# A change to a kernel

A Trainium2 kernel in Tile. Each change is traced through the code before it is run; then its result is given, and at the end why.

## The inputs

From the reference program:

~~~python
D_MODEL = 1024
BATCH = 1
SEQ = 512
DEPTH = 1
HEAD_DIM = 64
MIX_WIDTH = D_MODEL
ATTN_WIDTH = MIX_WIDTH // 2
FOURIER_WIDTH = MIX_WIDTH - ATTN_WIDTH
N_FOURIER_GROUPS = FOURIER_WIDTH // HEAD_DIM
N_Q_HEADS = ATTN_WIDTH // HEAD_DIM
Q_PER_KV = 4
N_KV_HEADS = N_Q_HEADS // Q_PER_KV
KV_WIDTH = N_KV_HEADS * HEAD_DIM
IN_PROJ_WIDTH = FOURIER_WIDTH + ATTN_WIDTH + 2 * KV_WIDTH
WINDOW = 128
BLOCK = 128
N_BUCKETS = 32
MAX_DISTANCE = 128
N_EXPERTS = 16
CAPACITY_FACTOR = 2
D_EXPERT = 1024
N_ADA = 6
EPS = 1e-6
DEPTH_2 = 2
BLOCK_Q = 128
NORM_EPS = 1e-6
MLA_HEADS = 8
MLA_Q_RANK = 256
MLA_KV_RANK = 128
MLA_NOPE = 64
MLA_ROPE = 32
MLA_V = 64
ROPE_BASE = 10000.0
DIFF_HEADS = 4
DIFF_QK = 64
DIFF_V = 2 * DIFF_QK
DIL_CONFIGS = ((128, 1), (512, 4), (2048, 16))
DIL_GROUPS = len(DIL_CONFIGS)
DIL_HEADS_PER_GROUP = 4
SB_HEADS = 4
D_FF = 2816
CONV_WIDTH = 3
EVEN_IN = sum(EVEN_SPLITS)
EVEN_OUT = MLA_HEADS * MLA_V + DIFF_HEADS * DIFF_V
SB_QKV = SB_HEADS * HEAD_DIM
def setup_inputs(seed=0):
    out = dict(first_inputs(seed))
    for name, value in second_inputs(seed + 1).items():
        if name != "x":
            out[name + "_2"] = value
    return out
def setup_inputs(seed=0):
    import zlib
    import numpy as np
    out = dict(_drawn_inputs(seed))
    spreads = {}
    factors = {'norm_mix_g': 8.0,
     'norm_ffn_g': 5.161,
     'b_fourier': 2.827,
     'q_norm_g': 8.0,
     'k_norm_g': 8.0,
     'sink': 8.0,
     'ev_cq_g_2': 6.716,
     'ev_ckv_g_2': 3.635,
     'ev_lam_k2_2': 34.176,
     'ffn_conv_b_2': 16.749,
     'ev_lam_q1_2': 8.0,
     'ev_lam_k1_2': 8.0,
     'ev_lam_q2_2': 5.296,
     'ev_subln_g_2': 8.0,
     'ev_post_g_2': 6.221,
     'od_pre_g_2': 5.303,
     'od_post_g_2': 6.708,
     'ffn_pre_g_2': 3.275,
     'ffn_post_g_2': 4.685}
    for name, (base, spread) in spreads.items():
        noise = np.random.default_rng([zlib.crc32(name.encode()), seed]).standard_normal(out[name].shape)
        drawn = base * np.exp(spread * noise) if base else spread * noise
        out[name] = __import__('jax').numpy.asarray(drawn.astype(out[name].dtype))
    for name, factor in factors.items():
        out[name] = (out[name] * factor).astype(out[name].dtype)
    return out
~~~

## The kernel

This version passes the check below. Parts that the changes do not touch are left out, as marked.

~~~python
import math
from contextlib import ExitStack
import numpy as np
import concourse.bass as bass
import concourse.tile as tile
from concourse import mybir
F32 = mybir.dt.float32
F32R = mybir.dt.float32r
BF16 = mybir.dt.bfloat16
I32 = mybir.dt.int32
U32 = mybir.dt.uint32
AF = mybir.ActivationFunctionType
OP = mybir.AluOpType
AX = mybir.AxisListType
PSUM = bass.MemoryType.PSUM
DRAM = bass.MemoryType.DRAM
S = 512
D = 1024
EPS = 1e-6
NEG = -1e30
NE = 16
CAP = 64
DFF = 2816
# ... lines 24 to 30 stand in the diff
NFIRST = 4
GROUPS = {1: (0, 1), 3: (2, 3), 5: (4, 5), 6: (6,), 7: (7,)}
FILL = (0, 2, 2, 3, 3, 2, 2, 2, 0, 0, 0)
ODD = ("v0 v1 d0 d0 d0 d0 d0 d0 d0 d0 s0 d1 s0 d1 s0 d1 d0 d1 d1 s0 d1 s1 s0 d1 d1 s1 d1 s1 s1 s1").split()
def _s(w, cols):
    k = w.shape[0] // 128
    return w[:, cols].reshape(k, 128, -1, 128).transpose(1, 2, 0, 3).reshape(128, -1)
def _m(w, k0, kn, n0, nn):
    return w[k0 * 128:(k0 + kn) * 128, n0:n0 + nn].reshape(kn, 128, nn).transpose(1, 0, 2).reshape(128, -1)
def _moe_order():
    o = [("g", 0), ("u", 0)]
    for e in range(NE):
        if e + 1 < NE:
            o.append(("g", e + 1))
        o.append(("d", e))
        if e + 1 < NE:
# ... lines 47 to 49 left out
def weight_chunks(phase):
# ... lines 51 to 53 left out
    if phase == "A":
# ... lines 55 to 73 left out
        for j in range(2):
            add("u", 2048, lambda z, j=j: _s(z["w_in"][0], slice(j * 256, j * 256 + 256)))
# ... lines 76 to 78 left out
        orow = np.array(list(range(512)) + [512 + (kv * 4 + r) * 64 + d for r in range(4) for kv in range(2)
                                            for d in range(64)])
        for half in range(2):
            for h in range(2):
                add("o", 2048, lambda z, h=h, half=half: _m(z["w_out"][0][orow], 4 * h, 4, half * 512, 512))
                if half:
# ... lines 85 to 90 left out
    if phase == "C":
# ... lines 92 to 94 left out
        for j in range(4):
            cols = np.array(list(range(416 + j * 128, 544 + j * 128)) + list(range(928 + j * 128, 1056 + j * 128)))
# ... lines 97 to 99 left out
        uq = np.array([h * 96 + c for h in range(8) for c in (list(range(96)) + list(range(80, 96)) + list(range(64, 80)))])
# ... lines 101 to 104 left out
        for half in range(2):
            for h in range(2):
                add("o", 2048, lambda z, h=h, half=half: _m(z["ev_w_out_2"][0], 4 * h, 4, half * 512, 512))
    if phase in "DF":
        l = "DF".index(phase)
        for a, b in SEGS:
            for j in range(a, b):
                cols = np.array(list(range(j * 128, j * 128 + 128)) + list(range(DFF + j * 128, DFF + j * 128 + 128)))
                add("up", 2048, lambda z, cols=cols, l=l: _s(z["ffn_w_up_2"][l], cols))
            for half in range(2):
                for k0 in range(a, b, 4):
                    kn = min(4, b - k0)
                    add("down", kn * 512,
                        lambda z, k0=k0, kn=kn, half=half, l=l: _m(z["ffn_w_down_2"][l], k0, kn, half * 512, 512))
    if phase == "E":
        w = "od_w_in_2"
        def qk(q0, k0):
            cols = np.array(list(range(q0, q0 + 128)) + list(range(k0, k0 + 128)))
            add("qk", 2048, lambda z, cols=cols: _s(z[w][0], cols))
        seen = set()
        for st in ODD:
# ... lines 126 to 130 left out
            elif st not in seen:
                seen.add(st)
                if st[0] == "s":
                    qk(2304 + i * 128, 2560 + i * 128)
                else:
                    for g in range(3):
                        qk(g * 256 + i * 128, 768 + g * 256 + i * 128)
        for half in range(2):
            add("o", 2048, lambda z, half=half: _m(z["od_w_out_2"][0], 0, 4, half * 512, 512))
# ... lines 140 to 171 left out
def constants():
# ... lines 173 to 189 left out
    half, mexact = 16, 8
    n = np.abs(rel)
    nf = np.maximum(n, 1).astype(f)
    large = mexact + (np.log(nf / f(mexact)) / f(math.log(128 / mexact)) * f(half - mexact)).astype(np.int32)
    large = np.minimum(large, half - 1)
    bucket = np.where(rel > 0, half, 0) + np.where(n < mexact, n, large)
# ... lines 196 to 221 left out
    pm = np.zeros((128, 4, 4, 128))
    for i in range(4):
        for q in range(128):
            pm[q, i, q % 4, 32 * i + q // 4] = 1.0
    c["perm"] = pm.reshape(128, -1)
    c["permt"] = pm.transpose(3, 1, 2, 0).reshape(128, -1)
    c["iota"] = np.broadcast_to(np.arange(512, dtype=f), (128, 512))
    return {n: np.ascontiguousarray(v, dtype=f) for n, v in c.items()}
class Kernel:
    def __init__(self, tc, ap, out, ctx, phases="ABCDEF", taps=None):
# ... lines 232 to 234 left out
        self.chunks = [(ph, n, w) for ph in phases for n, w, _ in weight_chunks(ph)]
# ... lines 236 to 243 left out
        self.sp = pool("sp", 4)
        self.nrm = pool("nrm", 2)
        self.ps = pool("ps", 1, space=PSUM)
# ... lines 247 to 271 left out
        return self.ps.tile([128, 512], F32, name="mm", tag="mm", bufs=4)
    def tp(self):
        return self.ps.tile([128, 512], F32, name="tp", tag="tp", bufs=2)
    def av(self):
        return self.ps.tile([128, 512], F32, name="av", tag="av", bufs=2)
# ... lines 277 to 330 left out
        mm(ps, a[0], b[0], start=start, stop=False)
        mm(ps, a[0], b[1], start=False, stop=False)
        mm(ps, a[1], b[0], start=False, stop=stop)
    def split(self, hi, lo, src):
        self.nc.scalar.copy(hi, src)
        self.nc.vector.tensor_tensor(lo, src, hi.bitcast(F32), op=OP.subtract)
    def rstd(self, ssq, n, dim, add=None):
        nc, sp = self.nc, self.sp
        v, y, t = (sp.tile([128, n], F32, name="rs_" + a, tag=f"rs_{a}{n}", bufs=4 if n < 8 else 1) for a in "vyt")
        add = self.eps if add is None else add
        nc.scalar.activation(y, ssq, AF.Ln, scale=1.0 / dim, bias=add)
        nc.vector.tensor_scalar(v, ssq, 1.0 / dim, add, op0=OP.mult, op1=OP.add)
        nc.scalar.activation(y, y, AF.Exp, scale=-0.5)
# ... lines 344 to 365 left out
    def transpose_split(self, rows, c, hT, bank=None, diag=None):
# ... lines 367 to 389 left out
        nc, sp = self.nc, self.sp
# ... lines 391 to 394 left out
        self.nc.scalar.activation(v, ssq, AF.Identity, scale=1.0 / D, bias=self.eps)
# ... lines 396 to 398 left out
    def proj_s(self, hT, w, ps, kn=8):
# ... lines 400 to 406 left out
    def proj_m(self, lhs, name, chunks, tot, cols, evac, residue=False, banks=None, tail=0, fill=None, hook=None, scale=None, lag=1):
# ... lines 408 to 442 left out
    def pool(self, es, name, bufs=1, **k):
        return es.enter_context(self.tc.tile_pool(name=name, bufs=bufs, reuse_waits="tile", **k))
    def phase_a(self, moe, pre):
        nc, tc, sp = self.nc, self.tc, self.sp
        with ExitStack() as es:
# ... lines 448 to 458 left out
            rows = {"g1": g1, "g2": moe.tile([128, D], F32, name="row_g2")}
# ... lines 460 to 559 left out
            pm = self.av()
# ... lines 561 to 568 left out
            pm = self.av()
# ... lines 570 to 576 left out
            def second(i):
                if i == 0:
                    accs = [sums(3), sums(1)]
                    pm = self.mm()
# ... lines 581 to 594 left out
            qz = p.tile([128, 4, 2, 512], F32, name="qz")
            nc.gpsimd.memset(qz[64:, :, 0, :], 0.0)
            nc.gpsimd.memset(qz[:64, :, 1, :], 0.0)
            kT = p.tile([128, 512], F32, name="kT")
# ... lines 599 to 667 left out
                es_ = sp.tile([128, 8], F32, name="es", bufs=2)
# ... lines 669 to 712 left out
            def ahead(n):
                for _ in range(n):
                    self.fetch(next(late), self.pre, NPRE)
            ahead(2)
            o0 = self.pos
            def after(ci):
                self.fetch(o0 + 2 + ci + ci * FILL[9], self.wp, 2)
                if ci == 1:
                    ahead(NPRE - 2)
            px = self.pool(es, "a_x")
# ... lines 723 to 725 left out
            for half in range(2):
                sl = slice(half * 512, half * 512 + 512)
                def evac(c, ps):
                    nc.vector.tensor_tensor(self.x[:, c, sl], self.x[:, c, sl], ps, op=OP.add)
                    if half:
# ... lines 731 to 733 left out
                self.proj_m(yT, "o", 2, 8, 512, evac, tail=4 * half, scale=g1[:, sl], fill=(lambda i: fill(FILL[9 + i], self.tp)) if half else after)
    def t5_bias(self, p, tmp):
# ... lines 736 to 740 left out
        ps = self.tp()
        self.pin(nc.tensor.matmul(ps[:8], tab, t5[:33], start=True, stop=True))
        v = tmp.tile([8, 512], F32, name="t5v")
        nc.scalar.copy(v, ps[:8])
# ... lines 745 to 752 left out
    def fourier_mats(self, p, tmp):
# ... lines 754 to 757 left out
        for n in ("cd", "sd"):
# ... lines 759 to 764 left out
            nc.scalar.copy(m[:64, :, :64], p4[:64, :, 0])
# ... lines 766 to 768 left out
    def fourier(self, att, uE, uO, yT, mats):
# ... lines 770 to 776 left out
        for dst, u, m in ((va, uE, mats[0]), (vb, uO, mats[1])):
            for s in range(2):
# ... lines 779 to 782 left out
                nc.scalar.copy(dst[:, s], ps)
        ps = self.tp()
# ... lines 785 to 787 left out
        for d in range(4):
            sl = slice(d * 128, (d + 1) * 128)
# ... lines 790 to 801 left out
            self.split(yT[0][:, d], yT[1][:, d], y)
    def router(self, ep, ones):
        nc, sp = self.nc, self.sp
# ... lines 805 to 807 left out
        wr = pr.tile([128, 2, 8, NE], F32, name="wr")
        nc.gpsimd.dma_start(wr[:, 0], self.ap["w_router"].rearrange("(k p) e -> p k e", p=128))
        nc.vector.scalar_tensor_tensor(wr[:, 1], wr[:, 0], -1.0, self.a2[:, :, None].to_broadcast([128, 8, NE]),
                                       op0=OP.mult, op1=OP.mult)
        ps = self.tp()
        for k in range(8):
            nc.tensor.matmul(ps[:1, :NE], self.sh2[:, k:k + 1], wr[:, 0, k], start=(k == 0), stop=(k == 7))
        crow = pr.tile([1, NE], F32, name="crow")
        nc.scalar.activation(crow, ps[:1, :NE], AF.Copy, scale=-1.0)
        ps = self.tp()
        nc.tensor.matmul(ps[:, :NE], ones[:1], crow, start=True, stop=True)
        con = pr.tile([128, NE], F32, name="con")
        nc.scalar.copy(con, ps[:, :NE])
        ps = self.tp()
        nc.tensor.transpose(ps[:16, :128], self.mod2.rearrange("p t k -> p (t k)"), self.ident)
        flat = pr.tile([16, 128], F32, name="flat")
        nc.scalar.copy(flat, ps[:16, :128])
        md = self.dram.tile([16, 128], F32, name="md")
        nc.gpsimd.dma_start(md, flat)
        mod = pr.tile([128, 2, D], F32, name="mod")
        self.hd = self.dram.tile([S, D], F32, name="hd")
        self.affT = pr.tile([32 + NE, 256], F32, name="affT")
        nc.gpsimd.memset(self.affT, 0.0)
        aff = pr.tile([128, 4, 32 + NE], F32, name="aff")
        nc.gpsimd.memset(aff, 0.0)
        def route(c):
            if c == 0:
                self.pin(nc.gpsimd.dma_start(mod.rearrange("p t d -> p (t d)"),
                                             bass.AP(tensor=md.tensor, offset=md.offset, ap=[[0, 128], [1, 2 * D]])))
            r = self.rstd(self.ssq(self.x[:, c]), 1, D)
            xn = self.nrm.tile([128, D], F32, name="xn", tag="xn")
            nc.scalar.activation(xn, self.x[:, c], AF.Copy, scale=r)
# ... lines 840 to 846 left out
        def logits(c, r):
            hT = pr.tile([128, 8, 128], F32, name="h2T", bufs=2)
            for g in range(2):
# ... lines 850 to 856 left out
                else:
                    nc.scalar.copy(dst, pt)
            yield
            pl = self.tp()[:, :NE]
            for k in range(8):
                nc.tensor.matmul(pl, hT[:, k], wr[:, 1, k], start=(k == 0), stop=(k == 7))
            e = sp.tile([128, NE], F32, name="re")
# ... lines 864 to 867 left out
            nc.scalar.activation(e, e, AF.Exp, scale=-1.0, bias=m, accum_out=den)
            nc.vector.reciprocal(den, den)
            p0 = c // 2 * 32
            nc.vector.tensor_scalar(aff[:, c, p0:p0 + NE], e, den, None, op0=OP.mult)
            yield
            pt = self.tp()
            nc.tensor.transpose(pt[:p0 + NE, :128], aff[:, c, :p0 + NE], self.ident)
            nc.vector.tensor_copy(self.affT[p0:p0 + NE, c % 2 * 128:c % 2 * 128 + 128], pt[p0:p0 + NE, :128])
        return route
    def phase_b(self, er, ep, after):
        nc, tc, sp = self.nc, self.tc, self.sp
# ... lines 879 to 881 left out
        for i in range(2 + NRAW):
            if i == 2 + NFIRST:
                self.pin(nc.sync.dma_start(self.hd[384:], self.last))
            ins = self.fetch(self.pos + i, *((self.wp, 2) if i < 2 else (pc, NRAW)))
            if i >= 2 + NFIRST:
                self.pin(ins)
        idxT = sp.tile([128, NE], F32, name="idxT", bufs=1)
        gT = sp.tile([128, NE], F32, name="gT", bufs=1)
        idxg = sp.tile([CAP, NE], I32, name="idxg", bufs=1)
        affT, pr = self.affT, self.pr
        M = 32 + NE
        vm = pr.tile([M, CAP], F32, name="vm")
        iu = pr.tile([M, CAP], U32, name="iu")
        vi = pr.tile([M, 2, 2, CAP], F32, name="vi")
        nc.gpsimd.memset(vi, 0.0)
        for r in range(CAP // 8):
            s8 = slice(8 * r, 8 * r + 8)
            nc.vector.max(out=vm[:, s8], in_=affT)
            nc.vector.max_index(out=iu[:, s8], in_max=vm[:, s8], in_values=affT)
            if r < CAP // 8 - 1:
                nc.vector.match_replace(out=affT, in_to_replace=vm[:, s8], in_values=affT, imm_value=-1.0)
        dup2 = lambda t: t[:, None].to_broadcast([NE, 2, CAP])
        nc.vector.tensor_copy(vi[:NE, 1], dup2(iu[:NE]))
        nc.vector.tensor_scalar(vi[32:, 1], dup2(iu[32:, ::-1]), 256.0, None, op0=OP.add)
        nc.scalar.copy(vi[:NE, 0], dup2(vm[:NE]))
        nc.scalar.copy(vi[32:, 0], dup2(vm[32:, ::-1]))
        pt = self.tp()
        for t in (1, 0):
            nc.tensor.transpose(pt[:, t * 64:t * 64 + M], vi[:, t].rearrange("p a b -> p (a b)"), self.ident[:M, :M])
        tv = sp.tile([128, 2, 2, NE], F32, name="tv", bufs=1)
        nc.vector.tensor_copy(tv, pt[:, :128].rearrange("p (t h e) -> p t h e", t=2, h=2)[:, :, :, :NE])
        ge = sp.tile([128, NE], F32, name="ge", bufs=1)
        nc.vector.tensor_tensor(ge, tv[:, 0, 0], tv[:, 0, 1], op=OP.is_ge)
        nc.vector.tensor_tensor(idxT, tv[:, 1, 0], tv[:, 1, 1], op=OP.subtract)
        nc.vector.tensor_tensor(idxT, idxT, ge, op=OP.mult)
        nc.vector.tensor_tensor(idxT, idxT, tv[:, 1, 1], op=OP.add)
        nc.vector.tensor_copy(idxg, idxT[:CAP])
        nc.vector.tensor_tensor(gT, tv[:, 0, 0], tv[:, 0, 1], op=OP.max)
        idxp, gp = (sp.tile([128, NE // 2], F32, name=n, bufs=1) for n in ("idxp", "gp"))
        for i in range(2):
            h = slice(i * CAP, i * CAP + CAP)
            nc.vector.tensor_copy(idxp[h], idxT[h, i::2])
            nc.vector.tensor_copy(gp[h], gT[h, i::2])
        self.er.close()
        pw = self.pool(el, "b_w", 2)
        pm = None
        ring = [(self.wp, 2)] * 2 + [(pc, NRAW)] * NRAW
        self.rings = (ring * 12 * NE)[:12 * NE - len(ring) - NPRE]
        self.late = 3
        xs = {}
        xfull = pw.tile([128, 2, len(WHOLE), 128], F32, name="xfull", bufs=1)
        afull = pw.tile([128, len(WHOLE), 128], F32, name="afull", bufs=1)
        nc.gpsimd.memset(xfull, 0.0)
        nc.gpsimd.memset(afull, 0.0)
        def gather(e):
            xg = self.nrm.tile([128, D], F32, name="xn", tag="xn")
            nc.gpsimd.indirect_dma_start(out=xg[:CAP], out_offset=None, in_=self.hd[:, :],
                                         in_offset=bass.IndirectOffsetOnAxis(ap=idxg[:, e:e + 1], axis=0))
            yield
            st = pw.tile([128, 8, 128], F32R, name="xs")
            xs[e] = st, xfull[:, e % 2]
            for g in range(2):
                pt = self.tp()
                for k in range(4):
                    kk = 4 * g + k
                    nc.tensor.transpose(pt[:, k * CAP:(k + 1) * CAP], xg[:CAP, kk * 128:(kk + 1) * 128],
                                        self.ident[:CAP, :CAP])
                t = pt[:, :4 * CAP].rearrange("p (k c) -> p k c", k=4)
                self.split(st[:, 4 * g:4 * g + 4, :CAP], st[:, 4 * g:4 * g + 4, CAP:], t)
                for n, k in enumerate(WHOLE):
                    if k // 4 == g:
                        nc.scalar.copy(xfull[:, e % 2, n, :CAP], t[:, k % 4])
                yield
        def prod(name, stat, full, hooks):
            ps = [self.mm() for _ in range(2)]
            k = 0
            for j in range(4):
                for w in self.pieces(name, 1024, [i - 2 * j for i in WHOLE]):
                    for gen in hooks.get(k, ()):
                        next(gen, None)
                    for half in range(2):
                        sl = slice(half * 512, half * 512 + 512)
                        if k in WHOLE:
                            nc.tensor.matmul(ps[half], full[:, WHOLE.index(k)], w[:, sl], start=(k == 0), stop=(k == 7))
                            continue
                        for q in range(2):
                            nc.tensor.matmul(ps[half], stat[:, k], w[q][:, 0, sl],
# ... lines 969 to 972 left out
        def first(t, e, hooks):
            ps = prod(t, *xs[e], hooks)
            if t == "g":
                d = pw.tile([128, D], F32, name="ag", bufs=1)
            else:
                d = self.nrm.tile([128, D], F32, name="xn", tag="xn")
            asb[t, e] = d
            for half in range(2):
                nc.scalar.copy(d[:, half * 512:half * 512 + 512], ps[half])
        act = {}
        def activ(e):
            a = [asb.pop((t, e)) for t in "gu"]
            last = e + 1 == NE
            st = pw.tile([128, 8, 128], F32R, name="act", tag="xs" if last else "act", bufs=2 if last else 1)
            full = xfull[:, NE % 2] if last else afull
            act[e] = st, full
            for g in range(2):
# ... lines 990 to 994 left out
                                         start=True, stop=True)
                sg = pw.tile([128, 4, CAP], F32, name="sg", bufs=1)
                nc.scalar.activation(sg, pg.rearrange("p (k c) -> p k c", k=4)[:, :, :CAP], AF.Silu)
                nc.vector.tensor_tensor(sg, sg, pu.rearrange("p (k c) -> p k c", k=4)[:, :, :CAP], op=OP.mult)
                self.split(st[:, 4 * g:4 * g + 4, :CAP], st[:, 4 * g:4 * g + 4, CAP:], sg)
                for n, k in enumerate(WHOLE):
                    if k // 4 == g:
                        nc.scalar.copy(full[:, n, :CAP], sg[:, k % 4])
                yield
        ys = {}
        rows = {}
        def down(e, hooks):
            nonlocal pm, iota
            ps = prod("d", *act.pop(e), hooks)
            if pm is None:
                ep.close()
                pm = self.pool(er, "b_m", side="right")
                self.parts = ([(self.wp, 3)] * 3 + [(pm, NPART)] * NPART) * 8 * NE
                del self.parts[(3 * NE - 4) * (8 - len(WHOLE)):]
                iota = self.const_load(pm, "iota")
            own, other = (slice(i * CAP, i * CAP + CAP) for i in (e % 2, 1 - e % 2))
            if e % 2 == 0:
                rows[e // 2] = pm.tile([128, D], F32, name="yt", bufs=1)
            t = rows[e // 2]
            for half in range(2):
                sl = slice(half * 512, half * 512 + 512)
                a = pm.tile([128, 512], F32, name="ya", bufs=2)
                nc.scalar.copy(a[own], ps[half][other])
                nc.vector.tensor_tensor(t[own, sl], ps[half][own], a[own], op=OP.add)
        iota = None
        def pair(p, n):
            t = rows.pop(p)
            y = pm.tile([128, 2, D], F32R, name="y", bufs=3)
            ph = pm.tile([128, S], F32R, name="ph", bufs=3)
            ys[p] = y, ph
            for i in range(n):
                sl = slice(i * D // n, (i + 1) * D // n)
                nc.vector.scalar_tensor_tensor(t[:, sl], t[:, sl], gp[:, p:p + 1], self.g2[:, sl], op0=OP.mult, op1=OP.mult)
                if i == 0:
                    nc.vector.tensor_scalar(ph, iota, idxp[:, p:p + 1], None, op0=OP.is_equal)
                    yield
                self.split(y[:, 0, sl], y[:, 1, sl], t[:, sl])
            yield
        def scatter(ps_, c):
            for half in range(2):
                sl = slice(half * 512, half * 512 + 512)
                ps = self.av()
                n = 0
                for p in ps_:
                    y, ph = ys[p]
                    for q in range(2):
                        n += 1
                        nc.tensor.matmul(ps, ph[:, c * 128:(c + 1) * 128], y[:, q, sl], start=(n == 1),
                                         stop=(n == 2 * len(ps_)))
                xc = self.x[:, c, sl]
                nc.vector.tensor_tensor(xc, xc, ps, op=OP.add)
                yield
        def scatters(ps_):
            for c in range(4):
                yield from scatter(ps_, c)
        gath, acts, none = gather(0), None, iter(())
        for _ in range(3):
            next(gath)
        scat = fin = none
        for t, e in _moe_order():
            if t == "g":
                gath = gather(e + 1) if e + 1 < NE else none
                first(t, e, {0: [gath], 1: [acts or none], 3: [acts or none], 4: [scat], 7: [scat]})
            elif t == "u":
                fresh = fin is not none
                first(t, e, {1: [fin], 2: [gath], 3: [none if fresh else scat], 4: [gath], 5: [fin],
                             7: [none if fresh else scat]})
                fin = none
                acts = activ(e)
            else:
                down(e, {1: [acts], 3: [acts], 4: [scat], 5: [scat], 6: [scat], 7: [scat]} if e + 2 == NE else {})
                if e % 2:
                    p = e // 2
                    fin = pair(p, 2 if e + 1 == NE else 1)
                    if p in GROUPS:
                        list(scat)
                        scat = scatters(GROUPS[p]) if e + 1 < NE else none
        list(fin)
        el.close()
        self.table()
        nxt = after()
        for c in range(4):
            list(scatter(GROUPS[NE // 2 - 1], c))
            nxt(c)
    def pipeline(self, units):
        units = list(units)
        for n in range(len(units) + 2):
            for m in (n, n - 1, n - 2):
                if 0 <= m < len(units):
                    next(units[m], None)
    def causal(self, pool, lhs, rhs, bias, scale):
        nc, sp = self.nc, self.sp
        s = pool.tile([128, 1280], F32, name="sc", tag="sc", bufs=4)
        mx = sp.tile([128, 4], F32, name="c_mx")
        den = sp.tile([128, 4], F32, name="c_den")
        for i in range(4):
# ... lines 1096 to 1100 left out
            nc.vector.tensor_scalar(mx[:, i:i + 1], mx[:, i:i + 1], -scale, None, op0=OP.mult)
            nc.scalar.activation(s[:, o:o + W], s[:, o:o + W], AF.Exp, bias=mx[:, i:i + 1], scale=scale,
                                 accum_out=den[:, i:i + 1])
        return s, den
    def causal_t(self, pool, s):
        nc = self.nc
        outs = []
        for j in range(4):
# ... lines 1109 to 1116 left out
            else:
                nc.scalar.copy(pT[:, :W], pt[:, :W])
            outs.append(pT[:, :W])
        return outs
    def gain(self, pool, name, off=0, tag="gain"):
        return self.row_load(pool, name, D, off, tag=tag, pin=True)
    def open_c(self, es):
        self.c_h = self.pool(es, "c_h")
        self.c_hT = self.pair_tile(self.c_h, "hT")
        return self.normer(self.gain(self.moe, "ev_pre", 0, "row_sh2"), self.c_hT, self.tp)
    def phase_c(self, after):
        nc, tc, sp = self.nc, self.tc, self.sp
        lam_init = 0.8 - 0.6 * math.exp(-0.3 * 0)
        hp, hT = self.c_h, self.c_hT
        with ExitStack() as es:
            ep = es.enter_context(ExitStack())
            p = self.pool(ep, "c_p")
            qz = p.tile([128, 4, 2, S], F32, name="qz")
            kT2 = p.tile([128, 4, S], F32, name="kT2")
            dv = p.tile([128, 4, S], F32, name="dv")
            kTs = p.tile([128, 2, S], F32, name="kTs")
            V = p.tile([128, 4, S], F32, name="V")
# ... lines 1139 to 1159 left out
            nc.gpsimd.memset(qz[64:, :, 0, :], 0.0)
            nc.gpsimd.memset(qz[:64, :, 1, :], 0.0)
# ... lines 1162 to 1164 left out
            def evac(c, ps):
# ... lines 1166 to 1169 left out
                nc.scalar.copy(kr[:, c], ps[:, 384:416])
# ... lines 1171 to 1176 left out
                sl = slice(c * 128, (c + 1) * 128)
                self.split(cT[0][:, :, sl], cT[1][:, :, sl], pt[:, :384].rearrange("p (k t) -> p k t", k=3))
            self.proj_m(hT, "a", 2, 8, 416, evac)
            for h in range(4):
                for t, w in enumerate(self.pieces("dqk", 128)):
                    ps = self.mm()
                    self.proj_s(hT, w, ps)
                    if t == 0:
                        nc.scalar.copy(qz[:64, h, 0], ps[:64])
                        nc.vector.tensor_copy(qz[64:, h, 1], ps[64:])
                    else:
                        nc.scalar.copy(kT2[:, h], ps)
            self.proj_m(hT, "dv", 2, 8, 512, lambda c, ps: nc.scalar.copy(dv[:, c], ps))
# ... lines 1190 to 1202 left out
            for t in range(2):
                nc.scalar.copy(kTs[64:, t], pt[64:])
# ... lines 1205 to 1207 left out
            wq = list(self.pieces("uq", 1024))
            wk = next(self.pieces("ukv", 1024))
            for c in range(4):
                sl = slice(c * 128, (c + 1) * 128)
                ps = self.mm()
                self.mm3(ps, (cT[0][:, 2, sl], cT[1][:, 2, sl]), (wk[0][:, 0, 512:], wk[1][:, 0, 512:]), True, True)
                nc.scalar.copy(V[:, c], ps)
            scale = float((64 + 32) ** -0.5)
            osum = {}
            def latent(h):
                hh, t = divmod(h, 2)
                if t == 0:
# ... lines 1220 to 1222 left out
                    nc.scalar.copy(kTs[:64, 0], psk[:64])
# ... lines 1224 to 1227 left out
                qT = p.tile([128, S], F32, name="qT", bufs=2)
                nc.scalar.copy(qT[:64], ps[:64])
                nc.vector.tensor_tensor(qT[64:], ps[64:], rq[64:], op=OP.mult)
                yield
                s, r = self.causal(p, qT, kTs[:, t], cm, scale)
                nc.vector.reciprocal(r, r)
                yield
# ... lines 1235 to 1240 left out
                if t == 0:
                    osum[hh] = self.nrm.tile([128, D], F32, name="xn", tag="xn")[:, :512].rearrange(
# ... lines 1243 to 1246 left out
                if t == 1:
# ... lines 1248 to 1250 left out
                    self.split(yT[0][:, hh], yT[1][:, hh], pt)
            def differential(h):
                db = p.tile([128, S], F32, name="db", bufs=2)
                nc.gpsimd.dma_start(db, self.ap["alibi"][:, h * S:(h + 1) * S])
                yield
                s1, d1 = self.causal(p, qz[:, h, 0], kT2[:, h], db, 0.125)
                s2, d2 = self.causal(p, qz[:, h, 1], kT2[:, h], db, 0.125)
# ... lines 1258 to 1266 left out
                yield
# ... lines 1268 to 1273 left out
                o4f = self.nrm.tile([128, D], F32, name="xn", tag="xn")[:, :512]
# ... lines 1275 to 1286 left out
                nc.scalar.activation(yT[0][:, 4 + h], pt, AF.Copy, scale=gsub)
# ... lines 1288 to 1291 left out
            p = self.pool(es, "c_o")
            self.out_proj(p, yT, "o", 2, 8, "ev_post", 0, after(p))
    def out_proj(self, p, yT, name, chunks, tot, gain, off, nxt):
        nc = self.nc
        post = self.row_load(p, gain, D, off)
        nc.gpsimd.tensor_scalar(post, post, -0.5, None, op0=OP.mult)
        os_ = p.tile([128, 4, D], F32, name="osb")
        first = {}
        for half in range(2):
            sl = slice(half * 512, half * 512 + 512)
            def evac(c, ps):
                s = self.ssq(ps)
                nc.vector.tensor_tensor(os_[:, c, sl], ps, post[:, sl], op=OP.mult)
                if half == 0:
                    first[c] = self.half_sum(s)
                else:
                    return lambda: (self.post_norm(c, os_[:, c], first[c], s), nxt(c))
            self.proj_m(yT, name, chunks, tot, 512, evac, tail=2 * half)
    def phase_e(self, hT, after):
        nc, tc, sp = self.nc, self.tc, self.sp
        with ExitStack() as es:
            p = self.pool(es, "e_p")
            V = p.tile([128, 4, 4, 256], F32, name="Vo")
            yT = self.pair_tile(p, "yT", 4)
            hp = es.enter_context(ExitStack())
# ... lines 1317 to 1323 left out
            permt = permt.rearrange("p (i c q) -> p i c q", i=4, c=4)
            def value(t):
                dst = V[:, 1:3] if t else V[:, 0::3]
                def evac(c, ps):
                    ps = ps.rearrange("p (t n) -> p t n", t=2)
                    if c % 2:
                        nc.vector.tensor_copy(dst[:, :, c], ps)
                    else:
                        nc.scalar.copy(dst[:, :, c], ps)
                self.proj_m(hT, "v", 2, 8, 512, evac, residue=t == 1)
            def qk(scale=1.0):
                qz = p.tile([128, 2, S], F32, name="qz", bufs=3)
                nc.gpsimd.memset(qz[64:, 0], 0.0)
                nc.gpsimd.memset(qz[:64, 1], 0.0)
                kT = p.tile([128, S], F32, name="kT", bufs=3)
                for t, w in enumerate(self.pieces("qk", 128)):
                    ps = self.mm()
                    self.proj_s(hT, w, ps)
                    if t == 0:
                        nc.scalar.activation(qz[:64, 0], ps[:64], AF.Copy, scale=scale)
                        nc.vector.tensor_scalar(qz[64:, 1], ps[64:], scale, None, op0=OP.mult)
                    else:
                        nc.scalar.copy(kT, ps)
                return qz, kT
            def stick(pr):
                qz, kT = qk(0.125)
                exps = []
                yield
                for t in range(2):
                    a = p.tile([128, 1280], F32, name="sba", bufs=2)
                    for i in range(4):
                        W, o = 128 * (i + 1), 64 * i * (i + 1)
                        z = self.mm()[:, :W]
                        nc.tensor.matmul(z, qz[:, t, i * 128:(i + 1) * 128], kT[:, :W], start=True, stop=True)
                        t1 = p.tile([128, S], F32, name="t1", bufs=2)[:, :W]
                        t2 = a[:, o:o + W]
                        nc.scalar.activation(t1, z, AF.Abs)
                        nc.scalar.activation(t1, t1, AF.Exp, scale=-1.0)
# ... lines 1362 to 1369 left out
                    yield
                for t, a in enumerate(exps):
                    pTs = self.causal_t(p, a)
                    po = self.av()
                    vs = slice(pr * 128, pr * 128 + 128)
                    for j in range(4):
                        nc.tensor.matmul(po[:, 128 * j:], V[:, 3, j, vs], pTs[j], start=(j == 0), stop=(j == 3))
                    sl = slice(t * 64, t * 64 + 64)
                    self.split(yT[0][sl, 2 + pr], yT[1][sl, 2 + pr], po[sl])
                    yield
# ... lines 1380 to 1400 left out
            def dilated(pr):
# ... lines 1402 to 1408 left out
                def near(qz, kT):
                    for t in range(2):
                        for i in range(4):
                            j0 = max(0, i - 1)
                            W = (i - j0 + 1) * 128
                            ps = self.mm()
                            nc.tensor.matmul(ps[:, :W], qz[:, t, i * 128:(i + 1) * 128], kT[:, j0 * 128:j0 * 128 + W],
                                             start=True, stop=True)
                            nc.vector.tensor_tensor_reduce(s0[t][:, i, 256 - W:], ps[:, :W], d0[:, t, 256 - W:], 1.0, NEG,
                                                           op0=OP.add, op1=OP.max, accum_out=mx[:, 0, i, t:t + 1])
                def far(g, db, qz, kT):
                    for t in range(2):
                        ps = self.mm()
                        for c in range(4):
                            sl = slice(c * 128, (c + 1) * 128)
                            nc.tensor.matmul(ps[:, sl], qz[:, t, c::4], kT[:, c::4], start=True, stop=True)
                        for c in range(4):
                            sl = slice(c * 128, (c + 1) * 128)
                            nc.vector.tensor_tensor_reduce(s12[g - 1][t][:, c], ps[:, sl], db[:, t], 1.0, NEG,
                                                           op0=OP.add, op1=OP.max, accum_out=mx[:, g, c, t:t + 1])
                o0 = qk()
                yield
                o1 = qk()
                near(*o0)
                yield
                o2 = qk()
                far(1, d1, *o1)
                yield
                far(2, d2, *o2)
                yield
                m0 = permute(mx[:, 0], perm, False)
                mp = sp.tile([128, 4, 2], F32, name="d_mp", bufs=2)
                nc.vector.tensor_tensor(mp, mx[:, 1], mx[:, 2], op=OP.max)
                nc.vector.tensor_tensor(mp, mp, m0, op=OP.max)
                mn = permute(mp, permt, True)
                for m in (mp, mn):
                    nc.vector.tensor_scalar(m, m, -0.125, None, op0=OP.mult)
                yield
                den = sp.tile([128, 3, 4, 2], F32, name="d_den", bufs=2)
                for t in range(2):
                    for i in range(4):
                        a = 128 if i == 0 else 0
                        nc.scalar.activation(s0[t][:, i, a:], s0[t][:, i, a:], AF.Exp, bias=mn[:, i, t:t + 1], scale=0.125,
                                             accum_out=den[:, 0, i, t:t + 1])
                    for g in (1, 2):
                        for c in range(4):
                            s = s12[g - 1][t][:, c]
                            nc.scalar.activation(s, s, AF.Exp, bias=mp[:, c, t:t + 1], scale=0.125,
# ... lines 1457 to 1463 left out
                yield
# ... lines 1465 to 1471 left out
                yield
                for t in range(2):
                    po = self.av()
                    vs = slice(pr * 128, pr * 128 + 128)
                    po4 = po.rearrange("p (a c) -> p c a", c=4)
                    for g in range(2):
# ... lines 1478 to 1481 left out
                        nc.scalar.copy(pT, pt)
# ... lines 1483 to 1500 left out
                    sl = slice(t * 64, t * 64 + 64)
                    self.split(yT[0][sl, pr], yT[1][sl, pr], po[sl])
                    yield
# ... lines 1504 to 1510 left out
            p = self.pool(es, "e_o")
            self.out_proj(p, yT, "o", 1, 4, "od_post", 0, after(p))
    def phase_ffn(self, l, hT, after):
        nc, tc, sp = self.nc, self.tc, self.sp
        with ExitStack() as es:
            p = self.pool(es, "f_p")
            post = self.row_load(p, "ffn_post", D, l * D)
            nc.gpsimd.tensor_scalar(post, post, -0.5, None, op0=OP.mult)
            os_ = p.tile([128, 4, D], F32, name="osb")
            aT = self.pair_tile(p, "aT", 11)
            def gated(j, pss):
                u = []
                for t, ps in enumerate(pss):
                    ch = t * NF + j
                    y = p.tile([128, S], F32, name=f"cv{t}", bufs=2)
                    nc.scalar.activation(y, ps, AF.Identity, scale=self.vcol(f"convw{l}", 88 + ch),
                                         bias=self.vcol(f"convb{l}", ch))
                    nc.vector.scalar_tensor_tensor(y[:, 1:], ps[:, :S - 1], self.vcol(f"convw{l}", 44 + ch), y[:, 1:],
                                                   op0=OP.mult, op1=OP.add)
                    nc.vector.scalar_tensor_tensor(y[:, 2:], ps[:, :S - 2], self.vcol(f"convw{l}", ch), y[:, 2:],
# ... lines 1531 to 1534 left out
                self.split(aT[0][:, j % 11], aT[1][:, j % 11], u[0])
            first = {}
            for si, (a, b) in enumerate(SEGS):
                for j in range(a, b):
                    ws = self.pieces("up", 128)
                    if j == 0:
                        pss = [self.mm(), self.mm()]
                        self.proj_first(hT, list(ws), pss)
# ... lines 1543 to 1551 left out
                for half in range(2):
                    sl = slice(half * 512, half * 512 + 512)
                    def evac(c, ps):
                        o = os_[:, c, sl]
                        if si == 0:
                            nc.scalar.copy(o, ps)
# ... lines 1558 to 1561 left out
                        if half == 0:
                            first[c] = self.half_sum(s)
                        else:
                            return lambda: (self.post_norm(c, os_[:, c], first[c], s), nxt(c))
                    self.proj_m(aT, "down", 3, 11, 512, evac, banks=[self.av] * 2 + [self.tp] * 2, tail=2 * half * si)
    def store_chunk(self, c):
        self.nc.sync.dma_start(self.out[c * 128:(c + 1) * 128], self.x[:, c])
def build(tc, ap, out, phases="ABCDEF", taps=None):
    with ExitStack() as ctx:
# ... lines 1571 to 1587 left out
        k.phase_e(hT[0], pre("ffn_pre", D))
        k.phase_ffn(1, hT[0], lambda pool: k.store_chunk)
def pack(z, phases="ABCDEF"):
# ... lines 1591 to 1593 left out
    a["rows"] = row_bank(z)
# ... lines 1595 to 1597 left out
    a["wts"] = np.concatenate([np.ascontiguousarray(fn(z)).reshape(-1) for ph in phases
                               for _, _, fn in weight_chunks(ph)])
    return {n: np.ascontiguousarray(v) for n, v in a.items()}
def kernel(**inputs):
    import concourse.bacc as bacc
    from concourse.bass_utils import run_bass_kernel_spmd
# ... lines 1604 to 1608 left out
    out = nc.dram_tensor("out", (S, D), F32, kind="ExternalOutput").ap()
# ... lines 1610 to 1612 left out
    return np.asarray(r.results[0]["out"]).reshape(1, S, D)
~~~

## The check

Each version is built for the chip and then run in the instruction-level simulator with its race detector on. The run must end, and the outputs must be finite and agree with the reference within bounds. A version can fail by a data race, a semaphore race, a deadlock, NaN or inf, wrong values, a read of memory that it has not written, or a refusal by the build. The simulator fills memory that was never written with NaN and refuses most reads of bytes that still belong to an earlier tile. Tile gives a tile its slot at its first write; tiles of one tag take their slots in the order in which the code first writes them, while other ready work may be reordered; a deadlock over slots is found when the kernel is built.

## Change 1, to the kernel above

~~~diff
--- before.py
+++ after.py
@@ -24,7 +24,7 @@
 NF = DFF // 128
 SEGS = ((0, 11), (11, 22))
 CW = 2048
-NPRE, NRAW, NPART = 6, 5, 3
+NPRE, NRAW, NPART = 6, 4, 4
 WHOLE = (5,)
 ROUTE = ((), (0,), (0, 1), (0, 1, 2, 3, 1, 2, 3, 2, 3))
 SIDE = ()
~~~

### Trace

1. The diff has one hunk. `NRAW` goes from 5 to 4 and `NPART` from 3 to 4, while `NPRE` stays 6.
   - `NRAW` sets the trip count of the opening fetch loop in `phase_b`, the slot count of the `pc` raw-weight tag, and the period and cut of `ring`.
   - `NPART` sets the entries for pool `b_m` in `self.parts` and the slots of split weight pieces there.
   - `NFIRST = 4` is untouched.

2. Opening loop: `for i in range(2 + NRAW)`.
   - Before, i ran 0 to 6. Trips 0 and 1 used `(self.wp, 2)`, and trips 2 to 6 used `(pc, 5)`.
   - Now i runs 0 to 5. Trips 0 and 1 use `wp`, and trips 2 to 5 use `(pc, 4)`, so four tiles fall on four slots.
   - The slots themselves are consistent: no fetch in this loop needs a fifth slot.

3. The same loop holds a conditional: `if i == 2 + NFIRST: self.pin(nc.sync.dma_start(self.hd[384:], self.last))`. Does it still fire?
   - 2 + NFIRST = 6. Before, trip i = 6 was the last trip and met it.
   - Now the trips are 0, 1, 2, 3, 4, 5, and the comparison is false on every one. The DMA is never issued.
   - `if i >= 2 + NFIRST: self.pin(ins)` also never fires. It only pins a fetch that no longer exists in this loop.

4. Who else writes `hd[384:]`?
   - `self.hd = self.dram.tile([S, D], F32, name="hd")` allocates 512 rows of DRAM, and the allocation writes nothing.
   - The per-chunk stores and the assignment of `self.last` lie in the left-out lines 840 to 846.
   - The printed store covers exactly rows 384 to 511, the rows of c = 3, from a tile called `last`. It is the only printed write of those rows. An unseen duplicate would make this store redundant, and no printed line shows one.

5. Who reads those rows?
   - `gather(e)` issues `indirect_dma_start(out=xg[:CAP], ..., in_=self.hd[:, :], in_offset=...idxg[:, e:e + 1])`.
   - `affT` has 256 columns in two halves. `p0 = c // 2 * 32` puts chunks 2 and 3 at partition 32 and up, and `c % 2 * 128` puts chunk 3 in columns 128 to 255. The indices from partition 32 up get `256.0` added, so chunk 3 is tokens 384 to 511.
   - Routing does not depend on `hd`, so these tokens stay candidates. With 16 experts of 64 slots over 512 tokens there are 1024 selections. On ordinary data a quarter of the tokens receives some of them, and most experts pick at least one.
   - `gather(0)` runs right after the ring set-up and is the first reader. If expert 0 picks no such row, a later expert will.

6. What follows from that read?
   - The unwritten DRAM bytes hold NaN. They reach `xg`, then `nc.tensor.transpose(pt[...], xg[:CAP...])`. They then pass through `split` into the expert matmuls.
   - No clamp or mask stands between, so finite but wrong values are not the first symptom. The origin is a read of memory that nothing wrote; NaN downstream is its consequence.

7. `ring = [(self.wp, 2)] * 2 + [(pc, NRAW)] * NRAW` has six entries.
   - `(ring * 12 * NE)[:12 * NE - len(ring) - NPRE]` keeps 192 - 6 - 6 = 180 entries.
   - The opening loop consumed six chunks, which matches `len(ring)`, and rotation restarts at `wp`. The count stays consistent with the old 192 - 7 - 6 = 179 after seven fetches.

8. `self.parts = ([(self.wp, 3)] * 3 + [(pm, NPART)] * NPART) * 8 * NE` now has period 7 and 896 entries.
   - The `del` starts at (48 - 4) × 7 = 308, which is below 896, so the list is long enough.
   - Each `pm` entry names four slots and four consecutive entries use them, so the rotation is regular. How `pieces` takes them is left out.

9. Space: a raw chunk is 2048 fp32, 8 KiB per partition, so `pc` loses 8 KiB. `b_m` gains one piece slot whose shape is left out. The pool totals cannot be formed from the printed lines, so a build refusal remains possible but unshown.

10. Could the missing store leave a hang? Among the data that it reads, the gather's remaining dependencies are on the other `hd` stores and on `idxg`. Tile generates the waits from recorded accesses, so no wait remains for an instruction that was never traced. The tile in `self.last` simply gets released earlier. No cycle appears.

11. Ranking: the dropped store of `hd[384:]` is certain on every schedule and is met at the first gather that selects a token of 384 or above. A space refusal is only possible. The forecast is a read of DRAM rows never written, with NaN as the other face of the same fault.

Verdict before the run: it reads memory that it has not written, or goes out of bounds (chance of passing: 4 in 100).

### Result

The version produced NaN or inf.

~~~text
NonfiniteError: hd_1580 has 18432 nan elements, 28.125% of the runs that the gather moves
~~~

## Trying a fix

Step 3 found it: the store of `hd[384:]` never fires. `hd_1580` is `self.hd`; 18432 NaN elements are 18 rows of 1024, 28.125% of the 64 gathered. The store must be issued unconditionally; placing it after the loop keeps it behind four raw fetches and leaves `NFIRST` alone.

~~~diff
--- before.py
+++ after.py
@@ -881,9 +881,6 @@
         dup = self.const_load(pc, "dup")
         for i in range(2 + NRAW):
-            if i == 2 + NFIRST:
-                self.pin(nc.sync.dma_start(self.hd[384:], self.last))
-            ins = self.fetch(self.pos + i, *((self.wp, 2) if i < 2 else (pc, NRAW)))
-            if i >= 2 + NFIRST:
-                self.pin(ins)
+            self.fetch(self.pos + i, *((self.wp, 2) if i < 2 else (pc, NRAW)))
+        self.pin(nc.sync.dma_start(self.hd[384:], self.last))
         idxT = sp.tile([128, NE], F32, name="idxT", bufs=1)
         gT = sp.tile([128, NE], F32, name="gT", bufs=1)
~~~

The store is traced once, after the same six fetches as in the passing version and before the first gather, so rows 384 to 511 are written and the gather waits for them. The removed pin concerned a seventh fetch that no longer exists. What remains open is what the first fault hid, the part of the run behind that gather; the fourth slot in `b_m` fitted and the shorter raw ring met no slot deadlock when the failing version was built. Both ring counts work out, so a pass is more likely. Chance of passing: 80 in 100.

The patched version passed the check.

The pass confirms that the store was what was missing, and that the fourth `b_m` slot and the shorter ring bring neither a space refusal nor a deadlock; the patched version was not run on a chip. The patch cures the fault and keeps both new counts. "must be issued unconditionally" is too strong: a condition that some trip meets would also do. With `NRAW` above `NFIRST` the patched code would issue the store after all the fetches of the loop and give up its place among them.

## Why change 1 failed

The deciding rule: inside the loop the store exists only if `NRAW` is greater than `NFIRST`. The trip count `2 + NRAW` and the test `i == 2 + NFIRST` come from separate constants, and the old value 5 exceeded 4 by just enough.

A chip would be harmed too: the printed code would gather rows that this kernel never stored, holding whatever the DRAM held, and feed them to the experts. Not run on a chip.

The trace in hindsight. The trace reached the real cause but named the wrong first symptom: it forecast a read of never-written memory, while the check reported NaN elements. Step 3 decided it.

Step 6 rightly says that the unwritten bytes hold NaN, but the check did not wait for them to spread: it reported the NaN in `hd` itself, in the runs the gather moves, before the transposes. The slip is in step 11, which puts "a read of DRAM rows never written" first.

The counts of steps 7 and 8 (180, 179, 896, 308) hold. Step 4 rested on left-out lines 840 to 846; the failing run settles that no other store filled every gathered row. The space doubt of step 9 is settled by the build, and the passing run of the patched version shows no hang with the new counts.

To carry over. When a constant that bounds a loop is changed, check every condition on the loop index against the new range of trips, because work tied to a trip that no longer occurs is never issued.
